# A change to a kernel

A Trainium2 kernel in raw Bass. Each change is traced through the code before it is run; then its result is given, and at the end why.

## The inputs

From the reference program:

~~~python
D_MODEL = 2048
BATCH = 1
SEQ = 512
DEPTH = 2
N_A_LAYERS = DEPTH // 2
N_B_LAYERS = DEPTH - N_A_LAYERS
EPS = 1e-6
ROPE_THETA = 500000.0
Q_BLOCK = 128
NEG = -1e30
MLA_HEADS = 16
MLA_Q_LORA = 512
MLA_KV_LORA = 512
MLA_NOPE = 128
MLA_ROPE = 64
MLA_QK = MLA_NOPE + MLA_ROPE
MLA_V = 128
MLA_WIDTH = MLA_HEADS * MLA_V
MLA_IN = MLA_Q_LORA + MLA_KV_LORA + MLA_ROPE + MLA_WIDTH
SWA_HEADS = 32
SWA_KV_HEADS = 8
SWA_GROUP = SWA_HEADS // SWA_KV_HEADS
SWA_HEAD_DIM = 64
SWA_ROPE = SWA_HEAD_DIM // 4
SWA_WINDOW = 128
SWA_WIDTH = SWA_HEADS * SWA_HEAD_DIM
SWA_KV_WIDTH = SWA_KV_HEADS * SWA_HEAD_DIM
SWA_IN = 2 * SWA_WIDTH
kernel_name = 'yoco_mla_swa_sink_hybrid'
_drawn_inputs = setup_inputs
def setup_inputs(seed: int = 0) -> dict:
    key = jax.random.key(seed)
    ks = jax.random.split(key, 24)
    f32 = jnp.float32
    def w(k, shape, fan_in):
        return jax.random.normal(k, shape, f32) * (fan_in ** -0.5)
    def gain(k, shape):
        return 1.0 + 0.02 * jax.random.normal(k, shape, f32)
    nA, nB = N_A_LAYERS, N_B_LAYERS
    x = jax.random.normal(ks[0], (BATCH, SEQ, D_MODEL), f32)
    offsets = jax.random.randint(ks[1], (BATCH, 1), 0, 4096, dtype=jnp.int32)
    positions = offsets + jnp.arange(SEQ, dtype=jnp.int32)[None, :]
    return {
        'x': x,
        'positions': positions,
        'a_norm': gain(ks[2], (nA, D_MODEL)),
        'a_w_in': w(ks[3], (nA, D_MODEL, MLA_IN), D_MODEL),
        'a_q_latent_norm': gain(ks[4], (nA, MLA_Q_LORA)),
        'a_w_q_up': w(ks[5], (nA, MLA_Q_LORA, MLA_HEADS * MLA_QK), MLA_Q_LORA),
        'a_kv_latent_norm': gain(ks[6], (nA, MLA_KV_LORA)),
        'a_w_kv_up': w(ks[7], (nA, MLA_KV_LORA, MLA_HEADS * (MLA_NOPE + MLA_V)), MLA_KV_LORA),
        'a_q_head_norm': gain(ks[8], (nA, MLA_QK)),
        'a_k_head_norm': gain(ks[9], (nA, MLA_QK)),
        'a_w_o': w(ks[10], (nA, MLA_WIDTH, D_MODEL), MLA_WIDTH),
        'kv_norm': gain(ks[11], (D_MODEL,)),
        'kv_w': w(ks[12], (D_MODEL, 2 * SWA_KV_WIDTH), D_MODEL),
        'kv_k_head_norm': gain(ks[13], (SWA_HEAD_DIM,)),
        'b_norm': gain(ks[14], (nB, D_MODEL)),
        'b_w_in': w(ks[15], (nB, D_MODEL, SWA_IN), D_MODEL),
        'b_q_head_norm': gain(ks[16], (nB, SWA_HEAD_DIM)),
        'b_sinks': 0.5 * jax.random.normal(ks[17], (nB, SWA_HEADS), f32),
        'b_w_o': w(ks[18], (nB, SWA_WIDTH, D_MODEL), SWA_WIDTH),
    }
def setup_inputs(seed=0):
    import zlib
    import numpy as np
    out = dict(_drawn_inputs(seed))
    spreads = {}
    factors = {'a_norm': 8.0,
     'a_q_latent_norm': 8.0,
     'a_kv_latent_norm': 8.0,
     'a_q_head_norm': 8.0,
     'a_k_head_norm': 8.0,
     'kv_norm': 8.0,
     'kv_k_head_norm': 8.0,
     'b_norm': 8.0,
     'b_q_head_norm': 8.0,
     'b_sinks': 196.972}
    for name, (base, spread) in spreads.items():
        noise = np.random.default_rng([zlib.crc32(name.encode()), seed]).standard_normal(out[name].shape)
        drawn = base * np.exp(spread * noise) if base else spread * noise
        out[name] = __import__('jax').numpy.asarray(drawn.astype(out[name].dtype))
    for name, factor in factors.items():
        out[name] = (out[name] * factor).astype(out[name].dtype)
    return out
~~~

## The kernel

This version passes the check below. Parts that the changes do not touch are left out, as marked.

~~~python
from contextlib import ExitStack
import concourse.bass as bass
from concourse import mybir
import numpy as np
ALU = mybir.AluOpType
ACT = mybir.ActivationFunctionType
F32 = mybir.dt.float32
F32R = mybir.dt.float32r
BF16 = mybir.dt.bfloat16
I32 = mybir.dt.int32
AX_X = mybir.AxisListType.X
P = 128
S = 512
TT = S // P
D = 2048
KD = D // P
EPS = 1e-6
THETA = 500000.0
NEG = -1e30
TWO_PI = 2.0 * np.pi
A_HEADS = 16
LORA = 512
KL = LORA // P
NOPE = 128
ROPE = 64
# ... lines 26 to 31 stand in the diff
B_KV = 8
B_GRP = B_HEADS // B_KV
HD = 64
B_ROPE = HD // 4
BH = B_ROPE // 2
B_SCALE = HD ** -0.5
B_GATE0 = B_HEADS * HD
NRAW = 4
UW = 1024
RING = 2
BW = 2 * UW
FIRST = 2 * RING
B_UP0 = 9
B_UP1 = 10
B_G0 = 11
B_GL = B_UP1 + 2 * (A_HEADS - 1)
B_WOA = B_GL + 1
# ... lines 49 to 53 left out
F_WOA = F_G + A_HEADS
# ... lines 55 to 84 left out
def loads(u0, more=0):
    return 16 * (more + u0 // NRAW + 1)
def trunk(nc, x, positions, a_norm, a_w_in, a_q_latent_norm, a_w_q_up, a_kv_latent_norm, a_w_kv_up,
          a_q_head_norm, a_k_head_norm, a_w_o, kv_norm, kv_w, kv_k_head_norm, b_norm, b_w_in,
          b_q_head_norm, b_sinks, b_w_o, og_a_dram, og_b_dram, out):
    with ExitStack() as ctx:
# ... lines 91 to 100 left out
        (x_hi, x_lo, w_hi, w_lo, raw, ident, ident_bf, mask, ones, gcol, g_qn, g_kn, g_bk, g_bq, sink,
         rope_cc, rope_ss, r_bc, rx, rx2, latm, lat, ssx, ms, ss8, m8, r8, nmx, den, esk, rden, sk4,
         em, exps, sq_acc, sqt, junk, free) = place(
            0, ("x_hi", [P, KD, S], F32R), ("x_lo", [P, KD, S], F32R), ("w_hi", [P, RING, BW], F32R),
            ("w_lo", [P, RING, BW], F32R), ("raw", [P, NRAW, UW], F32), ("ident", [P, P], F32),
            ("ident_bf", [P, P], BF16), ("mask", [P, 2 * P], BF16), ("ones", [P, P], F32),
            ("gcol", [P, 56], F32), ("g_qn", [P, QK], F32), ("g_kn", [P, QK], F32), ("g_bk", [P, HD], F32),
            ("g_bq", [P, HD], F32), ("sink", [P, 2, B_HEADS], F32), ("rope_cc", [P, TT, ROPE], F32),
            ("rope_ss", [P, TT, ROPE], F32), ("r_bc", [P, S], F32), ("rx", [P, TT], F32),
            ("rx2", [P, TT], F32), ("latm", [P, 8], F32), ("lat", [P, 8], F32), ("ssx", [P, TT], F32),
            ("ms", [P, 8], F32), ("ss8", [P, 32], F32), ("m8", [P, 32], F32), ("r8", [P, 32], F32),
            ("nmx", [P, 16], F32), ("den", [P, 16], F32), ("esk", [P, 16], F32), ("rden", [P, 16], F32),
            ("sk4", [P, 2, B_GRP], F32), ("em", [P, 8], F32), ("exps", [P, 32], F32),
            ("sq_acc", [P, 2, S], F32), ("sqt", [P, 2, S], F32), ("junk", [P, S], F32))
        c_hi, c_lo, a0 = place(free, ("c_hi", [P, 2 * KL, S], F32R), ("c_lo", [P, 2 * KL, S], F32R))
        a_tok, a_p1, a_p2, q_hi, q_lo, k_hi, k_lo, qr_s, kr_h, kr_l, prob, prob_t, v_cur, a1 = place(
            a0, ("a_tok", [P, TT, 2 * QK + VD], F32), ("a_p1", [P, TT, ROPE], F32),
# ... lines 118 to 124 stand in the diff
        gate, silu, og, a2 = place(tail, ("gate", [P, S], F32), ("silu", [P, S], F32), ("og", [P, S], F32))
        kr_rot, _ = place(a2, ("kr_rot", [P, TT, ROPE], F32))
        g_row_a, g_row, pos_row, pos_rowf, pos, inv, turn, red, fix, angle, red_s, red_c, _ = place(
            tail, ("g_row_a", [KD, P], F32), ("g_row", [40, P], F32), ("pos_row", [TT, P], I32), ("pos_rowf", [TT, P], F32),
            ("pos", [P, TT], F32), ("inv", [P, ROPE // 2], F32),
            *((n, [P, TT, ROPE // 2], F32) for n in ("turn", "red", "fix", "angle", "red_s", "red_c")))
        diag, kr_row, _ = place(tail, ("diag", [P, TT, P], F32), ("kr_row", [ROPE, S], F32))
        kr, kr_g, _ = place(tail + 4 * 2 * S, ("kr", [P, TT, ROPE], F32), ("kr_g", [P, TT, ROPE], F32))
        og_hi, og_lo, og_end = place(free, ("og_hi", [P, KD, S], F32R), ("og_lo", [P, KD, S], F32R))
        assert og_end <= tail
        kvb, ftt, ksq, p1, p2, p3, p4, q_tok, k_dup, b0 = place(
            free, ("kvb", [P, TT, 2 * B_KV * HD], F32), ("ftt", [P, 2, S], F32), ("ksq", [P, TT, S], F32),
            *((f"p{n}", [P, TT, B_KV, BH], F32) for n in range(1, 5)), ("q_tok", [P, TT, B_GRP * HD], F32),
            ("k_dup", [P, TT, 2 * HD], F32))
        assert b0 <= live
# ... lines 140 to 146 left out
        gate_ps, o_ps = bank("gate_ps"), bank("o_ps")
        s_ps = [bank("s_ps0"), bank("s_ps1")]
        t_ps = [bank("t_ps0"), bank("t_ps1")]
        pv_ps = [o_ps, gate_ps]
# ... lines 151 to 155 left out
        s_scaled, s_hi, s_lo, s_ft = sem("s_scaled"), sem("s_hi"), sem("s_lo"), sem("s_ft")
# ... lines 157 to 164 left out
        s_up, s_upev, s_m8, s_r8, s_norm = sem("s_up"), sem("s_upev"), sem("s_m8"), sem("s_r8"), sem("s_norm")
# ... lines 166 to 168 left out
        s_pv, s_gate, s_tanh, s_silu, s_og, s_ogst = (sem("s_pv"), sem("s_gate"), sem("s_tanh"), sem("s_silu"),
# ... lines 170 to 195 left out
        def _(sp):
            def load(c, more, per, dst_w, src):
                sp.wait_ge(s_lo, c + NRAW * per * more + 1)
# ... lines 199 to 202 left out
            def load_tile(c, more, per, w, col):
                for h in range(2):
                    load(c + h, more, per, P, w[:, 8 * h:8 * h + 8, bass.ds(col, P)])
            def load_up(c, more, per, head):
                load(c, more, per, QK, w_q_up[:, :, bass.ds(head * QK, QK)])
                load(c + 1, more, per, KVW, w_kv_up[:, :, bass.ds(head * KVW, KVW)])
# ... lines 209 to 220 left out
            load_tile(2 * B_G0, 0, 1, w_in_a, A_GATE0)
            def body_a(i, last):
                if not last:
                    load_up(2 * B_UP1, i, 1, i + 1)
                    load_tile(2 * B_G0, i, 1, w_in_a, i * P + A_GATE0)
                else:
                    load_tile(2 * B_GL, 0, 1, w_in_a, i * P + A_GATE0)
# ... lines 228 to 230 left out
            with sp.Fori(1, A_HEADS - 1) as i:
                body_a(i, False)
            body_a(A_HEADS - 1, True)
# ... lines 234 to 236 left out
            sp.wait_ge(s_og, A_HEADS)
            sp.dma_start(og_a_dram[A_HEADS - 1], og[:, :]).then_inc(s_ogst, 16)
# ... lines 239 to 247 left out
            def body_b(g, last):
                for r in range(2):
                    load_tile(2 * (B_B + 2 + r) + OGU - 8, g, 2, w_in_b, (2 * g - 2 + r) * P + B_GATE0)
                for r in range(2):
                    col = (2 * g + r) * P + B_GATE0 if last else (2 * g + 2 + r) * P
# ... lines 253 to 284 left out
        def _(pool):
# ... lines 286 to 290 left out
            def scale(c, more, per, col, w, skip=0):
                pool.wait_ge(ld[c % NRAW], loads(c, per * more))
# ... lines 293 to 296 left out
            def scale_tile(c, more, per, col):
                for h in range(2):
                    scale(c + h, more, per, col + 8 * h, P)
            def scale_up(c, more, per):
                scale(c, more, per, 48, QK)
                scale(c + 1, more, per, 52, KVW)
# ... lines 303 to 313 left out
            for j, f in enumerate(rope_freqs(ROPE)):
# ... lines 315 to 320 left out
            for l in range(2):
                for j in range(4):
                    scale_tile(8 * l + 2 * j, 0, 1, 0)
# ... lines 324 to 329 left out
            scale_tile(2 * 8, 0, 1, 0)
# ... lines 331 to 341 left out
            def rope_a(src, dst, prod_sem, prod, out_sem):
                hr = ROPE // 2
                nc.gpsimd.tensor_tensor(a_p1[:, :, :], src, rope_cc[:, :, :], ALU.mult)
                nc.gpsimd.tensor_tensor(a_p2[:, :, 0:hr], src[:, :, hr:ROPE], rope_ss[:, :, 0:hr], ALU.mult)
                nc.gpsimd.tensor_tensor(a_p2[:, :, hr:ROPE], src[:, :, 0:hr], rope_ss[:, :, hr:ROPE],
# ... lines 347 to 351 left out
            link(nc.gpsimd.tensor_tensor(kr_g[:, :, :], kr[:, :, :],
                                         g_kn[:, NOPE:QK].unsqueeze(1).to_broadcast([P, TT, ROPE]), ALU.mult))
# ... lines 354 to 356 left out
            def norm_a(i):
# ... lines 358 to 360 left out
                nc.gpsimd.tensor_tensor(a_tok[:, :, QK:K0], kr_rot[:, :, :],
                                        r8[:, 4:8].unsqueeze(2).to_broadcast([P, TT, ROPE]),
                                        ALU.mult).then_inc(s_krope, 1)
                pool.wait_ge(s_norm, i + 1)
                rope_a(a_tok[:, :, NOPE:QK], a_tok[:, :, NOPE:QK], s_qprod, i + 1, s_qrope)
            def p_norm(h, t):
                pool.wait_ge(s_rden, 4 * h + t + 1)
                w = P * (t + 1)
                v = prob[:, P_OFF[t]:P_OFF[t] + w]
                nc.gpsimd.tensor_tensor(v, v, rden[:, t:t + 1].to_broadcast([P, w]), ALU.mult).then_inc(s_pn, 1)
            scale_up(2 * B_UP1, 0, 1)
            norm_a(0)
            scale_tile(2 * B_G0, 0, 1, 0)
            def body_a(i, last):
# ... lines 375 to 386 stand in the diff
            for t in range(TT):
                p_norm(A_HEADS - 1, t)
            nc.gpsimd.memset(sq_acc[:, 0, :], 0.0).then_inc(s_acc, 1)
            def accumulate(j, r):
                pool.wait_ge(s_acc, j + 1)
                pool.wait_ge(s_x1sq, j + 1)
                nc.gpsimd.tensor_tensor(sq_acc[:, 0, :], sq_acc[:, 0, :], (silu if r else gate)[:, :],
                                        ALU.add).then_inc(s_acc, 1)
            for r in range(2):
                accumulate(r, r)
            with pool.Fori(0, KD // 2 - 2) as m:
                for r in range(2):
                    accumulate(2 * m + 2 + r, r)
            for r in range(2):
                scale_tile(2 * (B_KQV + r) + OGU, 0, 1, 16)
# ... lines 402 to 405 left out
            def rope_b(v, nh, psem, pcount, osem):
                u, w = v[:, :, :, 0:BH], v[:, :, :, BH:B_ROPE]
                shape = [P, TT, nh, BH]
                cos = rope_cc[:, :, 0:ROPE // 2:4].unsqueeze(2).to_broadcast(shape)
                sin = rope_ss[:, :, ROPE // 2:ROPE:4].unsqueeze(2).to_broadcast(shape)
# ... lines 411 to 417 left out
            def scale_kqv(n):
                scale_tile(2 * (B_KQV + n) + OGU, 0, 1, 32 if n in (4, 5) else 16)
# ... lines 420 to 449 left out
            scale_tile(2 * B_B + OGU, 0, 1, 32)
# ... lines 451 to 453 left out
            scale_tile(2 * B_B + 2 + OGU, 0, 1, 32)
            def body_b(g):
                for r in range(2):
                    scale_tile(2 * (B_B + 2 + r) + OGU - 8, g, 2, 32)
# ... lines 458 to 469 left out
        def _(act):
            def copy(dst, src):
                return nc.scalar.activation(dst, src, ACT.Copy)
            def hi(c, more, per, slot, n, scaled, free_sem, free_count):
                u = c + NRAW * per * more
                if scaled is None:
                    act.wait_ge(ld[c % NRAW], loads(c, per * more))
                else:
                    act.wait_ge(s_scaled, u + 1 - scaled)
                act.wait_ge(free_sem, free_count)
                half = c % 2 * UW
                copy(w_hi[:, slot, half:half + n], raw[:, c % NRAW, 0:n]).then_inc(s_hi, 1)
            def hi_tile(c, more, per, slot, scaled, free_count):
                for h in range(2):
                    hi(c + h, more, per, slot, UW, scaled, s_ft, free_count)
# ... lines 485 to 495 left out
            for n in range(4 * TT):
                t, fg = n // 4, n % 4
                act.wait_ge(s_xt, n + 1)
                copy(x_hi[:, 4 * fg:4 * fg + 4, t * P:(t + 1) * P], blk(banks[n % 4][:, :], P)).then_inc(s_xhi, 1)
# ... lines 500 to 505 left out
            nc.scalar.activation(rope_ss[:, :, ROPE // 2:ROPE], red_s[:, :, :], ACT.Sin)
            act.wait_ge(s_red, 2)
            nc.scalar.activation(rope_cc[:, :, 0:ROPE // 2], red_c[:, :, :], ACT.Sin).then_inc(s_sin, 1)
# ... lines 509 to 514 left out
            for l in range(2):
                for j in range(4):
# ... lines 517 to 520 left out
                    elif n == 9:
                        hi(2 * B_UP0, 0, 1, 1, KL * QK, 0, s_ft, ft_done(7))
                        hi(2 * B_UP0 + 1, 0, 1, 1, UW, 0, s_ft, ft_done(7))
            def up_out(i, t):
                act.wait_ge(s_up, 4 * i + t + 1)
                src = ft_ps[t % 2]
                nc.scalar.activation(a_tok[:, t, 0:QK], src[:, 0:QK], ACT.Copy, scale=lat[:, t:t + 1])
                nc.scalar.activation(a_tok[:, t, K0:K0 + KVW], src[:, QK:QK + KVW], ACT.Copy, scale=lat[:, 4 + t:5 + t])
                nc.scalar.activation(sqt[:, t % 2, 0:QK], src[:, 0:QK], ACT.Square, scale=lat[:, t:t + 1],
                                     accum_out=ss8[:, t:t + 1])
                nc.scalar.activation(sqt[:, t % 2, QK:QK + NOPE], src[:, QK:QK + NOPE], ACT.Square, scale=lat[:, 4 + t:5 + t],
                                     accum_out=ss8[:, 4 + t:5 + t]).then_inc(s_upev, 1)
            def qk_high(i):
# ... lines 534 to 538 left out
                copy(qr_s[0:ROPE, :], s_ps[0][0:ROPE, :]).then_inc(s_qk_a, 1)
                copy(kr_h[ROPE:P, :], s_ps[0][ROPE:P, :]).then_inc(s_qk_a, 1)
                act.wait_ge(s_qk_a, 5 * i + 4)
                copy(kr_h[0:ROPE, :], kr_h[ROPE:P, :].bitcast(F32)).then_inc(s_qk_a, 1)
            def values(i):
                copy(v_cur[:, :, :], a_tok[:, :, 2 * QK:2 * QK + VD]).then_inc(s_vcur, 1)
# ... lines 545 to 553 left out
            def tanh_a(h):
                act.wait_ge(s_gate, h + 1)
# ... lines 556 to 559 left out
            hi(2 * B_UP1, 0, 1, 0, KL * QK, 0, s_ft, ft_done(8))
            up_out(0, 2)
            hi(2 * B_UP1 + 1, 0, 1, 0, UW, 0, s_ft, ft_done(8))
            up_out(0, 3)
            qk_high(0)
            values(0)
            def body_a(i, last):
                h = i - 1
                act.wait_ge(s_vcur, i)
                up_out(i, 0)
                exps_a(h, 0)
                hi(2 * B_G0 - 4, i, 1, 1, UW, 0, s_ft, i + 10)
                exps_a(h, 1)
                up_out(i, 1)
                hi(2 * B_G0 - 3, i, 1, 1, UW, 0, s_ft, i + 10)
                exps_a(h, 2)
                up_out(i, 2)
                exps_a(h, 3)
                up_out(i, 3)
# ... lines 579 to 584 stand in the diff
                act.wait_ge(s_pv, i)
                values(i)
            with act.Fori(1, A_HEADS - 1) as i:
                body_a(i, False)
# ... lines 589 to 597 stand in the diff
            def hi_og(u0, j0, j1):
                for j in range(j0, j1):
                    c = og_unit(u0, j)
                    act.wait_ge(ld[c % NRAW], loads(c))
                    copy(og_hi[:, 2 * j:2 * j + 2, :], blk(raw[:, c % NRAW, :], S)).then_inc(s_hi, 1)
            hi_og(U_OGA, 0, 2)
            pt_out(h)
            hi_og(U_OGA, 2, OGU // 2)
            tanh_a(h)
            hi_tile(second_tile(U_OGA), 0, 1, 0, None, F_WOA + 2)
            hi_og(U_OGA, OGU // 2, OGU)
            def x1_out(j, r):
                act.wait_ge(s_x1, j + 1)
                act.wait_ge(s_acc, j)
                nc.scalar.activation((silu if r else gate)[:, :], sqt[:, r, :], ACT.Square).then_inc(s_x1sq, 1)
                copy(x_hi[:, j, :], sqt[:, r, :]).then_inc(s_x1hi, 1)
            act.wait_ge(s_acc, 1)
            for r in range(2):
                act.wait_ge(s_x1, r + 1)
                nc.scalar.activation((silu if r else gate)[:, :], sqt[:, r, :], ACT.Square).then_inc(s_x1sq, 1)
                copy(x_hi[:, r, :], sqt[:, r, :]).then_inc(s_x1hi, 1)
# ... lines 619 to 664 left out
            def body_b(g):
# ... lines 666 to 681 left out
                hi(2 * B_B + OGU, g, 2, 1, UW, UNSCALED, s_ft, f0 + 5)
                qt_out(g)
                ptb_out(a4 + 3)
                hi(2 * B_B + 1 + OGU, g, 2, 1, UW, UNSCALED, s_ft, f0 + 5)
# ... lines 686 to 708 left out
            def y_out(n, r, count):
                act.wait_ge(s_ytr, n + 1)
                act.wait_ge(s_st[r], 16 * count)
# ... lines 712 to 721 left out
        def _(dve):
# ... lines 723 to 727 left out
            def lo(c, more, per, slot, n):
                dve.wait_ge(s_hi, c + NRAW * per * more + 1)
                half = c % 2 * UW
                nc.vector.tensor_tensor(w_lo[:, slot, half:half + n], raw[:, c % NRAW, 0:n],
                                        w_hi[:, slot, half:half + n].bitcast(F32), ALU.subtract).then_inc(s_lo, 1)
            def lo_tile(c, more, per, slot):
                for h in range(2):
                    lo(c + h, more, per, slot, UW)
# ... lines 736 to 743 left out
            for n in range(4 * TT):
                t, fg = n // 4, n % 4
                dve.wait_ge(s_xhi, n + 1)
                if n == 8:
                    dve.wait_ge(s_rows_t, 1)
                    nc.vector.tensor_copy(gcol[:, 0:KD], gate_ps[:, 0:KD]).then_inc(s_gcol, 1)
                    dve.wait_ge(s_xhi, n + 1)
                nc.vector.tensor_tensor(x_lo[:, 4 * fg:4 * fg + 4, t * P:(t + 1) * P], blk(banks[n % 4][:, :], P),
                                        x_hi[:, 4 * fg:4 * fg + 4, t * P:(t + 1) * P].bitcast(F32),
# ... lines 753 to 756 left out
            nc.vector.tensor_copy(gcol[:, KD:56], gate_ps[:, KD:56]).then_inc(s_gcol, 1)
            link(nc.vector.tensor_copy(pos[:, :], gate_ps[:, 64:64 + TT]))
# ... lines 759 to 762 left out
            lo_tile(0, 0, 1, 0)
            lo_tile(2, 0, 1, 1)
# ... lines 765 to 783 left out
            for n in range(8):
                r, l = n % 2, n // 4
                dve.wait_ge(s_csq, n + 1)
                dve.wait_ge(s_cacc, n + 2)
                nc.vector.tensor_tensor(sq_acc[:, l, :], sq_acc[:, l, :], sqt[:, r, :], ALU.add).then_inc(s_cacc, 1)
                dve.wait_ge(s_chi, n + 1)
                nc.vector.tensor_tensor(c_lo[:, n, :], ft_ps[r][:, :], c_hi[:, n, :].bitcast(F32),
                                        ALU.subtract).then_inc(s_clo, 1)
                if n + 2 <= 8:
                    lo_tile(2 * (n + 2), 0, 1, n % 2)
                else:
                    lo(2 * B_UP0, 0, 1, 1, KL * QK)
                    lo(2 * B_UP0 + 1, 0, 1, 1, UW)
                if n == 1:
                    dve.wait_ge(s_sin, 1)
# ... lines 799 to 805 stand in the diff
            dve.wait_ge(s_ft, ft_done(8))
            nc.vector.tensor_copy(kr_row[:, :], ft_ps[0][0:ROPE, :]).then_inc(s_krrow, 1)
# ... lines 808 to 814 stand in the diff
            dve.wait_ge(s_rbp, 1)
            nc.vector.tensor_copy(r_bc[:, :], gate_ps[:, :]).then_inc(s_rbc, 1)
            dve.wait_ge(s_kr, 1)
            sq_kr = blk(junk[:, 0:TT * ROPE], ROPE)
            link(nc.vector.tensor_tensor(sq_kr, kr[:, :, :], kr[:, :, :], ALU.mult))
            link(nc.vector.tensor_reduce(em[:, 4:8], sq_kr, AX_X, ALU.add))
            nc.vector.tensor_scalar(em[:, 4:8], em[:, 4:8], 1.0 / QK, EPS, ALU.mult, ALU.add).then_inc(s_em, 1)
            def means_a(i):
                dve.wait_ge(s_upev, 4 * i + 4)
                nc.vector.scalar_tensor_tensor(out=m8[:, 0:8], in0=ss8[:, 0:8], scalar=1.0 / QK, in1=em[:, :],
                                               op0=ALU.mult, op1=ALU.add).then_inc(s_m8, 1)
            def norm_a(i):
                dve.wait_ge(s_r8, i + 1)
                for t in range(TT):
                    nc.vector.scalar_tensor_tensor(out=a_tok[:, t, 0:QK], in0=a_tok[:, t, 0:QK],
                                                   scalar=r8[:, t:t + 1], in1=g_qn[:, :], op0=ALU.mult, op1=ALU.mult)
                    ins = nc.vector.scalar_tensor_tensor(out=a_tok[:, t, K0:K0 + NOPE], in0=a_tok[:, t, K0:K0 + NOPE],
# ... lines 832 to 836 left out
            def qk_low(i):
# ... lines 838 to 842 left out
                rest(qr_s[ROPE:P, :], s_ps[0][0:ROPE, :], qr_s[0:ROPE, :])
                rest(kr_l[ROPE:P, :], s_ps[0][ROPE:P, :], kr_h[ROPE:P, :])
                rest(kr_l[0:ROPE, :], s_ps[0][ROPE:P, :], kr_h[ROPE:P, :]).then_inc(s_qk_d, 1)
# ... lines 846 to 856 left out
            def gate_a(h):
                dve.wait_ge(s_ft, h + ft_done(F_G))
                nc.vector.tensor_tensor(gate[:, :], gate_ps[:, :], r_bc[:, :], ALU.mult).then_inc(s_gate, 1)
# ... lines 860 to 870 left out
            lo(2 * B_UP1, 0, 1, 0, KL * QK)
            lo(2 * B_UP1 + 1, 0, 1, 0, UW)
            means_a(0)
            norm_a(0)
            qk_low(0)
            def body_a(i, last):
                h = i - 1
                max_a(h, 0)
                max_a(h, 1)
                rden_a(h, 0)
                lo(2 * B_G0 - 4, i, 1, 1, UW)
                max_a(h, 2)
                rden_a(h, 1)
                lo(2 * B_G0 - 3, i, 1, 1, UW)
                max_a(h, 3)
                rden_a(h, 2)
                rden_a(h, 3)
                means_a(i)
# ... lines 889 to 894 stand in the diff
                gate_a(h)
                qk_low(i)
                silu_a(h)
                og_a(h)
            with dve.Fori(1, A_HEADS - 1) as i:
                body_a(i, False)
            body_a(A_HEADS - 1, True)
            h = A_HEADS - 1
# ... lines 903 to 912 stand in the diff
            lo_tile(2 * B_WOA, 0, 1, 1)
            def lo_og(u0, j0, j1):
                for j in range(j0, j1):
                    c = og_unit(u0, j)
                    dve.wait_ge(s_hi, c + 1)
                    nc.vector.tensor_tensor(og_lo[:, 2 * j:2 * j + 2, :], blk(raw[:, c % NRAW, :], S),
                                            og_hi[:, 2 * j:2 * j + 2, :].bitcast(F32), ALU.subtract).then_inc(s_lo, 1)
            dve.wait_ge(s_qk, 3 * A_HEADS)
            dve.wait_ge(s_vcur, A_HEADS)
            lo_og(U_OGA, 0, 2)
            pt_out(h, 1)
            dve.wait_ge(s_score, 4 * A_HEADS)
            lo_og(U_OGA, 2, OGU // 2)
            pt_out(h, 3)
# ... lines 927 to 929 left out
            lo_tile(second_tile(U_OGA), 0, 1, 0)
            lo_og(U_OGA, OGU // 2, OGU)
            def residual(j, f, r, sem_r, sem_x, first=False):
# ... lines 933 to 935 left out
                nc.vector.tensor_tensor(junk[:, :], ft_ps[r][:, :], x_hi[:, j, :].bitcast(F32),
                                        ALU.add).then_inc(sem_r, 1)
                dve.wait_ge(sem_r, j + 1)
                nc.vector.tensor_tensor(sqt[:, r, :], junk[:, :], x_lo[:, j, :].bitcast(F32),
                                        ALU.add).then_inc(sem_x, 1)
            def x1_low(j, r):
                dve.wait_ge(s_x1hi, j + 1)
                nc.vector.tensor_tensor(x_lo[:, j, :], sqt[:, r, :], x_hi[:, j, :].bitcast(F32),
                                        ALU.subtract).then_inc(s_x1lo, 1)
            for r in range(2):
                residual(r, F_WOA + r, r, s_res, s_x1, r == 0)
                x1_low(r, r)
                lo_tile(2 * (B_WOA + 2 + r) + OGU, 0, 1, 1 - r)
            with dve.Fori(0, KD // 2 - 2) as m:
                for r in range(2):
                    residual(2 * m + 2 + r, 2 * m + F_WOA + 2 + r, r, s_res, s_x1)
                    x1_low(2 * m + 2 + r, r)
                    lo_tile(2 * (B_WOA + 4 + r) + OGU, m, 1, 1 - r)
            for r in range(2):
                residual(KD - 2 + r, F_WOA + KD - 2 + r, r, s_res, s_x1)
                x1_low(KD - 2 + r, r)
                lo_tile(2 * (B_KQV + r) + OGU, 0, 1, 1 - r)
# ... lines 958 to 964 stand in the diff
                                        ALU.mult).then_inc(s_fev, 1)
            def means_b(g):
                dve.wait_ge(s_qsq, g + 1)
                nc.vector.tensor_reduce(ss8[:, 0:16], ksq[:, :, 0:B_GRP * HD].rearrange("p t (h d) -> p t h d", d=HD), AX_X,
                                        ALU.add).then_inc(s_qred, 1)
                dve.wait_ge(s_qred, g + 1)
                nc.vector.tensor_scalar(m8[:, 0:16], ss8[:, 0:16], 1.0 / HD, EPS, ALU.mult, ALU.add).then_inc(s_qm, 1)
            def norm_b(g):
                v = q_tok[:, :, :].rearrange("p t (h d) -> p (t h) d", d=HD)
                dve.wait_ge(s_qpow, g + 1)
                nc.vector.tensor_tensor(v, v, r8[:, 0:16].unsqueeze(2).to_broadcast([P, 16, HD]),
                                        ALU.mult).then_inc(s_qs, 1)
                dve.wait_ge(s_qs, g + 1)
                nc.vector.tensor_tensor(v, v, g_bq[:, :].unsqueeze(1).to_broadcast([P, 16, HD]),
# ... lines 979 to 986 left out
            for n in range(10):
# ... lines 988 to 993 left out
                if n < 9:
                    lo_tile(2 * (B_KQV + n + 2) + OGU, 0, 1, 1 - n % 2)
                if n == 1:
                    dve.wait_ge(s_rbp, 2)
                    nc.vector.tensor_copy(r_bc[:, :], gate_ps[:, :]).then_inc(s_rbc, 1)
# ... lines 999 to 1058 left out
            def body_b(g):
# ... lines 1060 to 1064 left out
                lo_tile(2 * B_B + 2 + OGU - 8, g, 2, 0)
                ptb_out(c)
                max_b(c + 1, 1)
                lo(2 * B_B + 4 + OGU - 8, g, 2, 1, UW)
                ft_tok(8 + 2 * g, 0, q_tok[:, :, 0:P])
                prob_b(c + 1, 1)
                lo(2 * B_B + 5 + OGU - 8, g, 2, 1, UW)
                ptb_out(c + 1)
                max_b(c + 2, 2)
                lo(2 * B_B + 6 + OGU - 8, g, 2, 0, UW)
                ft_tok(9 + 2 * g, 1, q_tok[:, :, P:2 * P])
                prob_b(c + 2, 2)
                lo(2 * B_B + 7 + OGU - 8, g, 2, 0, UW)
# ... lines 1078 to 1085 left out
                lo(2 * B_B + OGU, g, 2, 1, UW)
# ... lines 1087 to 1089 left out
                lo(2 * B_B + 1 + OGU, g, 2, 1, UW)
# ... lines 1091 to 1098 left out
            lo_tile(2 * B_GLB + 2 + OGU, 0, 1, 0)
# ... lines 1100 to 1103 left out
            lo_tile(2 * B_WOB + OGU, 0, 1, 1)
# ... lines 1105 to 1115 left out
            lo_tile(second_tile(U_OGB), 0, 1, 0)
# ... lines 1117 to 1120 left out
            for r in range(2):
                residual(r, F_WOB + r, r, s_yr, s_y, r == 0)
                lo_tile(2 * (B_WOB + 2 + r) + 2 * OGU, 0, 1, 1 - r)
            with dve.Fori(0, KD // 2 - 2) as m:
                for r in range(2):
                    dve.wait_ge(s_ytr, 2 * m + 1 + r)
                    residual(2 * m + 2 + r, 2 * m + F_WOB + 2 + r, r, s_yr, s_y)
                    lo_tile(2 * (B_WOB + 4 + r) + 2 * OGU, m, 1, 1 - r)
# ... lines 1129 to 1132 left out
        def _(pe):
            pe.sem_inc(s_ft, RING)
            def split_mm(dst, hi_a, lo_a, hi_b, lo_b, first, last):
                nc.tensor.matmul(dst, hi_a, hi_b, start=first, stop=False)
                nc.tensor.matmul(dst, hi_a, lo_b, start=False, stop=False)
                return nc.tensor.matmul(dst, lo_a, hi_b, start=False, stop=last)
            def tile(dst, slot, src_hi, src_lo, k0, k1):
                for k in range(k0, k1):
                    w = slice(k * P, (k + 1) * P)
                    mm = split_mm(dst[:, :], w_hi[:, slot, w], w_lo[:, slot, w], src_hi[:, k, :], src_lo[:, k, :],
                                  k == 0, k == KD - 1)
                if k1 == KD:
                    mm.then_inc(s_ft, 1)
            def split_ready(c, more, per):
                pe.wait_ge(s_lo, lo_done(c + NRAW * per * more))
            def whole_tile(dst, slot, c, more, per, src_hi, src_lo):
                split_ready(c, more, per)
                tile(dst, slot, src_hi, src_lo, 0, 8)
                split_ready(c + 1, more, per)
                tile(dst, slot, src_hi, src_lo, 8, KD)
            pe.wait_ge(s_const, 3)
            banks = t_ps + s_ps
            for n in range(4 * TT):
                t, fg = n // 4, n % 4
                if n == 8:
                    pe.wait_ge(s_small_a, 16)
                    nc.tensor.transpose(gate_ps[:, 0:KD], g_row_a[:, :], ident[0:KD, 0:KD]).then_inc(s_rows_t, 1)
                if fg == 0:
                    pe.wait_ge(ld_x[t], 16)
                if n >= 4:
                    pe.wait_ge(s_xlo, n - 3)
                for f in range(4):
                    mm = nc.tensor.transpose(banks[n % 4][:, f * P:(f + 1) * P],
                                             x_tok[:, t, (4 * fg + f) * P:(4 * fg + f + 1) * P], ident[:, :])
                mm.then_inc(s_xt, 1)
            pe.wait_ge(s_rows, 1)
            nc.tensor.transpose(gate_ps[:, KD:56], g_row[:, :], ident[0:40, 0:40])
            nc.tensor.transpose(gate_ps[:, 64:64 + TT], pos_rowf[:, :], ident[0:TT, 0:TT]).then_inc(s_rows_t, 1)
            pe.wait_ge(s_xlo, 4 * TT)
            with pe.Fori(0, 2) as l:
                for j in range(4):
                    pe.wait_ge(s_clo, 4 * l + j + 1)
# ... lines 1175 to 1181 stand in the diff
                                              ones[:, 0:1], start=True, stop=True)
                mm.then_inc(s_statp, 1)
            def spread():
                for t in range(TT):
                    mm = nc.tensor.matmul(gate_ps[:, t * P:(t + 1) * P], ones[:, :], diag[:, t, :], start=True, stop=True)
# ... lines 1187 to 1193 stand in the diff
                                         ident[0:ROPE, 0:ROPE])
            mm.then_inc(s_krt, 1)
            pe.wait_ge(s_diag, 1)
            spread()
            def up(i, t, slot, first=False):
                if t >= 2 or not first:
                    pe.wait_ge(s_upev, 4 * i + t - 1)
                dst = ft_ps[t % 2]
                tok = slice(t * P, (t + 1) * P)
                for k in range(KL):
                    w = slice(k * QK, (k + 1) * QK)
                    split_mm(dst[:, 0:QK], c_hi[:, k, tok], c_lo[:, k, tok], w_hi[:, slot, w], w_lo[:, slot, w],
                             k == 0, k == KL - 1)
                for k in range(KL):
                    w = slice(UW + k * KVW, UW + (k + 1) * KVW)
                    mm = split_mm(dst[:, QK:QK + KVW], c_hi[:, KL + k, tok], c_lo[:, KL + k, tok], w_hi[:, slot, w],
                                  w_lo[:, slot, w], k == 0, k == KL - 1)
                mm.then_inc(s_up, 1)
            def qk(i, n):
                col, dst = ((0, t_ps[0]), (K0, t_ps[1]), (NOPE, s_ps[0]))[n]
# ... lines 1214 to 1224 left out
                                 stop=True).then_inc(s_score, 1)
            def pt(h, kt):
                for t in range(kt, TT):
                    mm = nc.tensor.transpose(t_ps[kt % 2][:, (t - kt) * P:(t - kt + 1) * P],
                                             prob[:, P_OFF[t] + kt * P:P_OFF[t] + (kt + 1) * P], ident[:, :])
                mm.then_inc(s_pt, 1)
            def pv(h, kt):
                mm = nc.tensor.matmul(o_ps[:, kt * P:S], v_cur[:, kt, :], prob_t[:, PT_OFF[kt]:PT_OFF[kt] + PT_W[kt]],
                                      start=kt == 0, stop=kt == TT - 1)
                if kt == TT - 1:
                    mm.then_inc(s_pv, 1)
            pe.wait_ge(s_clo, 10)
            for c in range(2):
                split_ready(2 * B_UP0 + c, 0, 1)
            for t in range(TT):
# ... lines 1240 to 1246 stand in the diff
            qk(0, 0)
            qk(0, 1)
            pe.wait_ge(s_qrope, 1)
            pe.wait_ge(s_krope, 1)
            qk(0, 2)
            def attend_a(h, t):
                if t == 0:
                    pe.wait_ge(s_qk_a, 5 * h + 5)
                    pe.wait_ge(s_qk_d, h + 1)
# ... lines 1256 to 1281 stand in the diff
                pe.wait_ge(s_norm, i + 1)
                qk(i, 0)
                qk(i, 1)
                pe.wait_ge(s_vcur, i)
                pv(h, 0)
                pv(h, 1)
                pe.wait_ge(s_qrope, i + 1)
                pe.wait_ge(s_krope, i + 1)
                qk(i, 2)
                pv(h, 2)
                pv(h, 3)
# ... lines 1293 to 1306 stand in the diff
            def og_tile(r, uw, u0, k0, k1):
                for k in range(k0, k1, 2):
                    if k % 8 == 0:
                        split_ready(uw + k // 8, 0, 1)
                    split_ready(og_unit(u0, k // 2), 0, 1)
                    tile(ft_ps[r], 1 - r, og_hi, og_lo, k, k + 2)
            pe.wait_ge(s_upev, 4 * A_HEADS)
            for k0, k1 in ((0, 8), (8, KD)):
                og_tile(0, 2 * B_WOA, U_OGA, k0, k1)
                og_tile(1, second_tile(U_OGA), U_OGA, k0, k1)
            with pe.Fori(0, KD // 2 - 1) as m:
                for r in range(2):
                    pe.wait_ge(s_res, 2 * m + 1 + r)
                    whole_tile(ft_ps[r], 1 - r, 2 * (B_WOA + 2 + r) + OGU, m, 1, og_hi, og_lo)
            def transpose_tile(n, r):
                pe.wait_ge(s_ftt, n + 1)
                for t in range(TT):
                    mm = nc.tensor.transpose(t_ps[r][:, t * P:(t + 1) * P], ftt[:, r, t * P:(t + 1) * P], ident[:, :])
                mm.then_inc(s_ftr, 1)
            pe.wait_ge(s_res, KD - 1)
            for k in range(KD):
                if k % 8 == 0:
                    split_ready(2 * B_KQV + OGU + k // 8, 0, 1)
                if k >= KD - 2:
                    pe.wait_ge(s_x1lo, k + 1)
                elif k == 0:
# ... lines 1333 to 1339 stand in the diff
            transpose_tile(0, 0)
            pe.wait_ge(s_diag, 2)
            spread()
            split_ready(2 * B_KQV + 3 + OGU, 0, 1)
            tile(ft_ps[1], 0, x_hi, x_lo, 8, KD)
            def kt(g):
                for t in range(TT):
                    mm = nc.tensor.transpose(t_ps[0][:, t * P:(t + 1) * P], k_dup[:, t, :], ident[:, :])
                mm.then_inc(s_kt, 1)
            def qt(g, r):
                for t in range(TT):
                    mm = nc.tensor.transpose(s_ps[r][:, t * P:(t + 1) * P], q_tok[:, t, r * P:(r + 1) * P], ident[:, :])
                mm.then_inc(s_qt, 1)
            pe.wait_ge(s_latm, 2)
            for n in range(2, 10):
                r = n % 2
                pe.wait_ge(s_ftt, n - 1)
                split_ready(2 * (B_KQV + n) + OGU, 0, 1)
                tile(ft_ps[r], 1 - r, x_hi, x_lo, 0, 8)
# ... lines 1359 to 1361 left out
                split_ready(2 * (B_KQV + n) + OGU + 1, 0, 1)
                if n < 9:
                    tile(ft_ps[r], 1 - r, x_hi, x_lo, 8, KD)
            tile(ft_ps[1], 0, x_hi, x_lo, 8, 11)
# ... lines 1366 to 1368 left out
            tile(ft_ps[1], 0, x_hi, x_lo, 11, 14)
# ... lines 1370 to 1372 left out
            tile(ft_ps[1], 0, x_hi, x_lo, 14, KD)
# ... lines 1374 to 1405 left out
            def body_b(g):
# ... lines 1407 to 1409 left out
                for j in range(4):
                    slot = (j + 1) % 2
# ... lines 1412 to 1416 left out
                    split_ready(u, g, 2)
                    tile(dst, slot, x_hi, x_lo, 0, 6)
# ... lines 1419 to 1428 left out
                    tile(dst, slot, x_hi, x_lo, 6, 8)
                    split_ready(u + 1, g, 2)
                    tile(dst, slot, x_hi, x_lo, 8, 11)
# ... lines 1432 to 1436 left out
                    tile(dst, slot, x_hi, x_lo, 11, 13)
# ... lines 1438 to 1446 left out
                    tile(dst, slot, x_hi, x_lo, 13, KD)
# ... lines 1448 to 1455 left out
            def gate_tile(r, k0, k1):
                if k0 % 8 == 0:
                    split_ready(2 * (B_GLB + r) + OGU + k0 // 8, 0, 1)
                if k0 < 8 < k1:
                    split_ready(2 * (B_GLB + r) + OGU + 1, 0, 1)
                tile(ft_ps[r], 1 - r, x_hi, x_lo, k0, k1)
# ... lines 1462 to 1484 left out
            for k0, k1 in ((8, KD - 2), (KD - 2, KD)):
                og_tile(0, 2 * B_WOB + OGU, U_OGB, k0, k1)
                og_tile(1, second_tile(U_OGB), U_OGB, k0, k1)
# ... lines 1488 to 1493 left out
            def out_tile(j, m, r):
                pe.wait_ge(s_yr, j - 1)
                c = 2 * (B_WOB + 2 + r) + 2 * OGU
                split_ready(c, m, 1)
# ... lines 1498 to 1500 left out
                split_ready(c + 1, m, 1)
# ... lines 1502 to 1522 left out
        args.append(nc.dram_tensor(n, (KD, P, S), _mybir.dt.float32, kind="Internal").ap())
# ... lines 1524 to 1527 left out
~~~

## The check

Each version is built for the chip and then run in the instruction-level simulator with its race detector on. The run must end, and the outputs must be finite and agree with the reference within bounds. A version can fail by a data race, a semaphore race, a deadlock, NaN or inf, wrong values, a read of memory that it has not written, or a refusal by the build. The simulator fills memory that was never written with NaN and refuses most reads of bytes that still belong to an earlier tile.

## Change 1, to the kernel above

~~~diff
--- before.py
+++ after.py
@@ -26,6 +26,7 @@
 QK = NOPE + ROPE
 VD = 128
 KVW = NOPE + VD
+K0 = QK + ROPE
 A_SCALE = QK ** -0.5
 A_GATE0 = 2 * LORA + ROPE
 B_HEADS = 32
@@ -118,7 +119,6 @@
             ("a_p2", [P, TT, ROPE], F32), *((n, [P, S], F32R) for n in ("q_hi", "q_lo", "k_hi", "k_lo")),
             ("qr_s", [P, S], F32R), ("kr_h", [P, S], F32R), ("kr_l", [P, S], F32R),
             ("prob", [P, 1280], F32), ("prob_t", [P, 1280], F32), ("v_cur", [P, TT, VD], F32))
-        K0 = QK + ROPE
         x_tok, x1 = place(a0, ("x_tok", [P, TT, D], F32))
         live = free + 8 * KD * S * 3 // 4
         tail = max(a1, x1, live + 41 * 512)
@@ -375,12 +375,15 @@
                 h = i - 1
                 p_norm(h, 0)
                 p_norm(h, 1)
-                if not last:
+                if last:
+                    scale_tile(2 * B_GL, 0, 1, 0)
+                else:
                     scale_up(2 * B_UP1, i, 1)
                 p_norm(h, 2)
                 p_norm(h, 3)
                 norm_a(i)
-                scale_tile(2 * B_GL if last else 2 * B_G0, 0 if last else i, 1, 0)
+                if not last:
+                    scale_tile(2 * B_G0, i, 1, 0)
             with pool.Fori(1, A_HEADS - 1) as i:
                 body_a(i, False)
             body_a(A_HEADS - 1, True)
@@ -579,6 +582,9 @@
                 if not last:
                     hi(2 * B_UP1, i, 1, 0, KL * QK, 0, s_up, 4 * i + 4)
                     hi(2 * B_UP1 + 1, i, 1, 0, UW, 0, s_up, 4 * i + 4)
+                else:
+                    for c in range(2):
+                        hi(2 * B_GL + c, 0, 1, 0, UW, 0, s_up, 4 * A_HEADS)
                 pt_out(h)
                 qk_high(i)
                 tanh_a(h)
@@ -589,9 +595,7 @@
             body_a(A_HEADS - 1, True)
             h = A_HEADS - 1
             exps_a(h, 0)
-            hi(2 * B_GL, 0, 1, 0, UW, 0, s_up, 4 * A_HEADS)
             exps_a(h, 1)
-            hi(2 * B_GL + 1, 0, 1, 0, UW, 0, s_up, 4 * A_HEADS)
             exps_a(h, 2)
             exps_a(h, 3)
             hi_tile(2 * B_WOA, 0, 1, 1, None, F_WOA + 1)
@@ -799,7 +803,7 @@
                     hr = ROPE // 2
                     nc.vector.tensor_scalar(rope_ss[:, :, 0:hr], rope_ss[:, :, hr:ROPE], -1.0, None, ALU.mult)
                     nc.vector.tensor_copy(rope_cc[:, :, hr:ROPE], rope_cc[:, :, 0:hr]).then_inc(s_tab, 1)
-            def spread(count):
+            def spread():
                 for t in range(TT):
                     ins = nc.vector.tensor_scalar(diag[:, t, :], ident[:, :], rx[:, t:t + 1], None, ALU.mult)
                 ins.then_inc(s_diag, 1)
@@ -808,7 +812,7 @@
             dve.wait_ge(s_statp, 1)
             nc.vector.tensor_copy(latm[:, :], t_ps[1][:, 0:8]).then_inc(s_latm, 1)
             dve.wait_ge(s_rx, 1)
-            spread(1)
+            spread()
             dve.wait_ge(s_krt, 1)
             nc.vector.tensor_tensor(kr[:, :, :], blk(t_ps[0][:, 0:TT * ROPE], ROPE),
                                     rx[:, :].unsqueeze(2).to_broadcast([P, TT, ROPE]), ALU.mult).then_inc(s_kr, 1)
@@ -889,6 +893,8 @@
                 if not last:
                     lo(2 * B_UP1, i, 1, 0, KL * QK)
                     lo(2 * B_UP1 + 1, i, 1, 0, UW)
+                else:
+                    lo_tile(2 * B_GL, 0, 1, 0)
                 pt_out(h, 1)
                 norm_a(i)
                 pt_out(h, 3)
@@ -903,10 +909,8 @@
             max_a(h, 0)
             max_a(h, 1)
             rden_a(h, 0)
-            lo(2 * B_GL, 0, 1, 0, UW)
             max_a(h, 2)
             rden_a(h, 1)
-            lo(2 * B_GL + 1, 0, 1, 0, UW)
             max_a(h, 3)
             rden_a(h, 2)
             rden_a(h, 3)
@@ -958,7 +962,7 @@
             dve.wait_ge(s_statp, 2)
             nc.vector.tensor_copy(latm[:, 0:TT], t_ps[1][:, 0:TT]).then_inc(s_latm, 1)
             dve.wait_ge(s_r1, 1)
-            spread(2)
+            spread()
             def ft_tok(n, r, dst):
                 dve.wait_ge(s_ftr, n + 1)
                 nc.vector.tensor_tensor(dst, blk(t_ps[r][:, :], P), rx[:, :].unsqueeze(2).to_broadcast([P, TT, P]),
@@ -1175,7 +1179,7 @@
                     whole_tile(ft_ps[j % 2], j % 2, 2 * j, l, 2, x_hi, x_lo)
             pe.wait_ge(s_clo, 9)
             whole_tile(ft_ps[0], 0, 16, 0, 1, x_hi, x_lo)
-            def token_sums(n, count):
+            def token_sums(n):
                 for r in range(n):
                     for t in range(TT):
                         mm = nc.tensor.matmul(t_ps[1][:, 4 * r + t:4 * r + t + 1], sq_acc[:, r, t * P:(t + 1) * P],
@@ -1187,7 +1191,7 @@
                 mm.then_inc(s_rbp, 1)
             pe.wait_ge(s_const, 6)
             pe.wait_ge(s_cacc, 2 + 8)
-            token_sums(2, 1)
+            token_sums(2)
             pe.wait_ge(s_krrow, 1)
             for t in range(TT):
                 mm = nc.tensor.transpose(t_ps[0][:, t * ROPE:(t + 1) * ROPE], kr_row[:, t * P:(t + 1) * P],
@@ -1240,7 +1244,8 @@
                 up(0, t, 1, t < 2)
             for c in range(2):
                 split_ready(2 * B_UP1 + c, 0, 1)
-            up(1, 0, 0)
+            for t in range(2):
+                up(1, t, 0)
             pe.wait_ge(s_latm, 1)
             pe.wait_ge(s_kr, 1)
             pe.wait_ge(s_norm, 1)
@@ -1256,26 +1261,30 @@
                 if t >= 2:
                     pe.wait_ge(s_exp, 4 * h + t - 1)
                 score(h, t)
-            def gate_and_probs(h, c, more, slot):
+            def gate_and_probs(h, c, more, slot, k0=0, k1=6, k2=11):
                 split_ready(c, more, 1)
-                tile(gate_ps, slot, x_hi, x_lo, 0, 6)
+                tile(gate_ps, slot, x_hi, x_lo, k0, min(k1, 8))
+                if k1 > 8:
+                    split_ready(c + 1, more, 1)
+                    tile(gate_ps, slot, x_hi, x_lo, 8, k1)
                 pe.wait_ge(s_pn, 4 * h + 4)
                 pt(h, 0)
                 pt(h, 1)
-                tile(gate_ps, slot, x_hi, x_lo, 6, 8)
-                split_ready(c + 1, more, 1)
-                tile(gate_ps, slot, x_hi, x_lo, 8, 11)
+                if k1 < 8:
+                    tile(gate_ps, slot, x_hi, x_lo, k1, 8)
+                    split_ready(c + 1, more, 1)
+                tile(gate_ps, slot, x_hi, x_lo, max(k1, 8), k2)
                 pe.wait_ge(s_pt_a, 2 * h + 1)
                 pt(h, 2)
                 pe.wait_ge(s_pt_d, 2 * h + 1)
                 pt(h, 3)
-                tile(gate_ps, slot, x_hi, x_lo, 11, KD)
+                tile(gate_ps, slot, x_hi, x_lo, k2, KD)
                 pe.wait_ge(s_pt_a, 2 * h + 2)
                 pe.wait_ge(s_pt_d, 2 * h + 2)
             def body_a(i, last):
                 h = i - 1
                 for t in range(TT):
-                    if t:
+                    if t >= 2:
                         up(i, t, 0)
                     attend_a(h, t)
                 gate_and_probs(h, 2 * B_G0 - 4, i, 1)
@@ -1293,14 +1302,17 @@
                 if not last:
                     for c in range(2):
                         split_ready(2 * B_UP1 + c, i, 1)
-                    up(i + 1, 0, 0)
+                    for t in range(2):
+                        up(i + 1, t, 0)
             with pe.Fori(1, A_HEADS - 1) as i:
                 body_a(i, False)
             body_a(A_HEADS - 1, True)
             h = A_HEADS - 1
+            split_ready(2 * B_GL, 0, 1)
+            tile(gate_ps, 0, x_hi, x_lo, 0, 4)
             for t in range(TT):
                 attend_a(h, t)
-            gate_and_probs(h, 2 * B_GL, 0, 0)
+            gate_and_probs(h, 2 * B_GL, 0, 0, 4, 10, 13)
             pe.wait_ge(s_vcur, A_HEADS)
             for kt in range(TT):
                 pv(h, kt)
@@ -1333,7 +1345,7 @@
                     pe.wait_ge(s_x1lo, KD - 2)
                 tile(ft_ps[0], 1, x_hi, x_lo, k, k + 1)
             pe.wait_ge(s_acc, KD + 1)
-            token_sums(1, 2)
+            token_sums(1)
             pe.wait_ge(s_res, KD)
             split_ready(2 * B_KQV + 2 + OGU, 0, 1)
             tile(ft_ps[1], 0, x_hi, x_lo, 0, 8)
~~~

### Trace

1. The diff, in order.
 - `K0 = QK + ROPE` moves from the function to module level; value 192 + 64 = 256.
 - Pool `body_a`: when last, `scale_tile(2 * B_GL, 0, 1, 0)` moves from the end to between `p_norm(h, 1)` and `p_norm(h, 2)`; raw slots, s_scaled.
 - ACT: `hi` of both B_GL units moves from the head-15 tail into `body_a(15)`; w_hi slot 0, s_hi, s_up.
 - DVE: `lo` of the same units moves likewise; w_lo slot 0, s_lo.
 - DVE `spread` and PE `token_sums` lose the argument `count`.
 - PE: `up(i + 1, 1, 0)` joins `up(i + 1, 0, 0)`; ft_ps[1], s_up, s_upev.
 - PE `gate_and_probs` gains k0, k1, k2; gate_ps, s_lo, t_ps.
 - PE: k tiles 0..3 of the last gate are issued before `attend_a(15, 0)`; gate_ps.

2. K0, `spread`, `token_sums`. K0 is defined before its use in the functions. The changed calls are `spread()`, `token_sums(2)` and `token_sums(1)`, which match the new signatures. PE's own `spread()` had no argument already. Closed.

3. Unit numbers. B_GL = 10 + 30 + 1 = 41? The definition reads `B_GL = B_UP1 + 2 * (A_HEADS - 1)`, with no added one, so it is 40 and its units are 80 and 81. In `body_a(i)` the up units are 20 + 4i and 21 + 4i, and ACT's gate units are `2 * B_G0 - 4` with more = i, or 18 + 4i and 19 + 4i. For i = 15 the gate units are 78 and 79, then 80 and 81 follow. Pool at i = 14 scales 76, 77, 78, 79; at i = 15 it scales 80, 81. ACT and DVE at i = 15 handle 78, 79, 80, 81, then WOA at 82. The s_scaled, s_hi and s_lo sequences stay in unit order. Closed.

4. Do the moved operations make a wait cycle? Pool's scale of 80 follows p_norm(14, 1), which needs s_rden 58, given by DVE before its lo of 80. ACT's hi of 80 waits s_scaled 81 and `s_up, 4 * A_HEADS` = 64, reached by up(15, 3). PE issues up(15, 3) between attend_a(14, 2) and attend_a(14, 3); it needs s_upev 62, from up_out(15, 1). ACT issues that after exps_a(14, 1) and before the new hi. SP issues the load of 80 and 81 in its own body 15, at the place where earlier trips load the up units. No cycle appears in the printed lines.

5. Is slot 0 of w_hi and w_lo free? The last reader of the up weights there is up(15, 3), which is the 64th s_up increment. ACT waits for it before writing w_hi; DVE waits s_hi 81 or 82, which follows that wait, before writing w_lo. Both are ordered.

6. `up(i + 1, 1, 0)`. At i = 0 (before the loop) up(1, 0) waits s_upev 3 and up(1, 1) waits s_upev 4. On the middle trip i = 7, up(8, 1) waits 4·8 + 0 = 32, which is up_out(7, 3), the last reader of ft_ps[1]. At i = 14, up(15, 1) waits 60, from up_out(14, 3), the same way. Does it disturb the hi that waits s_up 4i + 4? up(i + 1, ·) first needs split_ready of the units that this hi produces, so the count cannot be filled early. In `body_a` `if t >= 2` then issues only t = 2, 3, so each i still has four ups. The two moved ups read slot 0, whose next overwrite waits for all four. Closed.

7. `gate_and_probs` by default has k0, k1, k2 = 0, 6, 11: tile 0..5, transposes, 6..7, split_ready(c + 1), 8..10, then 11..15. This is the old order. With 4, 10, 13: tile 4..7, split_ready(81), 8..9, transposes, the `if k1 < 8` branch skipped, `max(10, 8)` to 13, then 13..15. Together with 0..3 every k occurs once, start is at k == 0 only, and s_ft is incremented once. The chain stays open in gate_ps over the scores, but those write other banks. Closed.

8. The early tile writes gate_ps:
 `split_ready(2 * B_GL, 0, 1)` / `tile(gate_ps, 0, x_hi, x_lo, 0, 4)`.
 The previous contents are gate tile 14, read by DVE in `gate_a(14)`: `nc.vector.tensor_tensor(gate[:, :], gate_ps[:, :], r_bc[:, :], ALU.mult).then_inc(s_gate, 1)`. What makes PE wait for that read?
 DVE's order in body 15 is: lo 78, lo 79, ..., means_a(15), lo_tile for 80 and 81, pt_out(14, 1), norm_a(15), pt_out(14, 3), gate_a(14), qk_low(15), silu_a, og_a.
 PE's waits after the last matmul of tile 14 are:
 - s_pt_d 2·14 + 2 = 30: from pt_out(14, 3), before gate_a(14).
 - s_pt_a 30: from ACT's pt_out(14), which comes before ACT's tanh_a(14), the step that waits s_gate.
 - s_norm 16: from norm_a(15), before gate_a(14).
 - s_vcur 15: values(14), one body earlier.
 - s_qrope 16 and s_krope 16: Pool, after r8 work, s_qrope also after s_norm, with no tie to s_gate.
 - s_lo for unit 80: its lo precedes gate_a(14).
 None covers gate_a(14).

9. What ordered it before? The first write of a gate tile used to follow `attend_a(h, 0)`, with `pe.wait_ge(s_qk_d, h + 1)`. For h = 15 that is s_qk_d 16, from qk_low(15), which DVE issues after gate_a(14). Its increment therefore implied that the read of gate_ps was over. In the loop this still holds: at i = 7, h = 6, attend_a(6, 0) waits s_qk_d 7, from qk_low(6), after gate_a(5). Only the tail now writes ahead of this wait.

10. Could the omitted lines 1214 to 1224 hold an order? They are the rest of `qk` and the start of `score`. `score` is first called for head 15 after the early tile. A wait inside `qk` on s_gate or s_qk_d cannot be ruled out from print, but the callers place the waits (s_norm, s_qrope, s_krope) outside `qk`. A wait in qk(15, ·) on qk_low(15) would even be circular, since qk_low(15) consumes what qk(15, 2) writes.

11. Is it harmful? Matmul k = 0 has start set and overwrites the whole gate_ps bank, while DVE may be reading the bank, or may not yet have begun. The Trainium skill's PSUM page says that TensorE writing and VectorE reading one bank and quadrant together raise `PSUM_COLLISION`, and that the hardware does not arbitrate. The pv and qk matmuls lie between the end of tile 14 and this write, which makes an overlap less likely in time but is no order. If PE overtakes, gate 14 is also wrong.

12. Weighing. Unit order, slot reuse, the ups and the tile split close. The open place is the write of gate_ps for head 15 against gate_a(14)'s read, with no semaphore path in the printed lines. The expected first failure is a race on gate_ps reported by the detector; wrong values would be only its consequence. The remaining doubt is the hidden part of `qk`.

Verdict before the run: it fails with a data race (chance of passing: 10 in 100).

### Result

The version failed with a data race.

~~~text
PsumBankConflict: PSUM bank conflict (core 0): PE WRITE(gate_ps) and the earlier DVE READ(gate_ps) both use PSUM bank 2, partitions 0-31, and nothing orders them: the earlier instruction is DVE instruction #574 and engine PE is only synchronized with DVE instructions through #573.
Prior Instruction I-2327 : DVE TensorTensor wait:S[s_ft]>=26 out=[dt.float32@gate_102_set:[[512, 128], [1, 512]]] in=[dt.float32@gate_ps_set:[[512, 128], [1, 512]], dt.float32@r_bc_66_set:[[512, 128], [1, 512]]] op=AluOpType.mult  update:S[s_gate]++1
Current Instruction I-4014 :  PE Matmult wait:S[s_lo]>=85 out=[dt.float32@gate_ps_set:[[512, 128], [1, 512]]] in=[dt.float32r@x_hi_49_set:[[8192, 128], [1, 512]], dt.float32r@w_hi_51_set:[[4096, 128], [1, 128]]] start_tensor_calc=True stop_tensor_calc=False tile_size=(128, 128) tile_position=(0, 0) 
~~~

## Trying a fix

Step 8 found this fault. The message's DVE read waits s_ft 26, gives s_gate and is gate_a(14); PE's matmul waiting s_lo 85 is the early tile. PE must wait s_gate 15 there, which keeps the tile ahead of attend_a(15, 0).

~~~diff
--- before.py
+++ after.py
@@ -1310,4 +1310,5 @@
             h = A_HEADS - 1
             split_ready(2 * B_GL, 0, 1)
+            pe.wait_ge(s_gate, A_HEADS - 1)
             tile(gate_ps, 0, x_hi, x_lo, 0, 4)
             for t in range(TT):
~~~

gate_a(h) raises s_gate to h + 1, so 15 means that the read of gate 14 is over. gate_a(15) needs the tile behind this wait, so its increment cannot fill the count. gate_a(14) needs only PE work issued before the wait, so no cycle appears. The split at k 4, 10 and 13 and the earlier units 80 and 81 have not yet run to the end; a second fault there, or an omitted line on s_gate, is the remaining doubt. Chance of passing: 90 in 100.

The patched version passed the check.

The run confirms the cure; the patched version was not run on a chip. The added wait names `gate_a(14)`'s own increment, 15, so it asks for no more order than the overwrite needs, and k tiles 0 to 3 stay ahead of `attend_a(15, 0)`. What it gives up is starting that tile while the read is pending, which was the race. The loop's gate writes still follow `attend_a` and show no other place to mend.

## Why change 1 failed

Two engines' accesses to one PSUM bank and quadrant must be ordered, by the message and by the Trainium skill's PSUM page. Before the change `pe.wait_ge(s_qk_d, h + 1)` in `attend_a` gave that order indirectly, ahead of the first gate write.

A chip would be exposed too: that page says an overlap raises `PSUM_COLLISION` and spoils reads. Whether the two overlap in time was not run.

The trace in hindsight. The forecast was right, and by the real cause. Step 8 decided it, by listing PE's waits after tile 14 and finding none that covers the read; step 9 named the lost order. Both hold.

Recounted and holding: units 80 and 81 for B_GL, `s_rden` 58, `s_upev` 62, 32 and 60, and the k split 0..3, 4..7, 8..9, 10..12, 13..15.

Step 10 left a doubt about the left-out lines of `qk` and `score`. The message settles it: nothing there joins PE to that DVE read. The patched version, which adds only the wait, passed, and so supports the closings on the moved ups and on slot 0.

To carry over. When the first matmul of an accumulation is moved ahead of another step, check whether a wait inside that step was what ordered it after another engine's last read of the same PSUM bank. Compare that read's place in its engine's queue with each increment the writer still waits for.
